# A change to a kernel

A Trainium2 kernel in raw Bass. Each change is traced through the code before it is run; then its result is given, and at the end why.

## The inputs

From the reference program:

~~~python
D_MODEL = 1024
BATCH = 1
SEQ = 512
DEPTH = 1
M_HEADS = 4
M_HEAD_DIM = 128
M_WIDTH = M_HEADS * M_HEAD_DIM
CONV_W = 4
CHUNK = 128
A_HEADS = 8
A_HEAD_DIM = 64
A_WIDTH = A_HEADS * A_HEAD_DIM
DIL_PATTERNS = ((128, 1), (512, 4), (2048, 16))
N_BUCKETS = 32
MAX_DISTANCE = 2048
MIX_WIDTH = M_WIDTH + A_WIDTH
IN_SIZES = (M_WIDTH, M_WIDTH, M_WIDTH, M_HEADS, M_HEADS, A_WIDTH, A_WIDTH, A_WIDTH)
IN_COLS = 3 * M_WIDTH + 2 * M_HEADS + 3 * A_WIDTH
PEER_HEADS = 8
N_KEYS = 128
N_EXPERTS = N_KEYS * N_KEYS
PEER_QDIM = 256
PEER_TOPK = 16
PEER_BLOCK = 128
EPS = 1e-6
DEPTH_2 = 2
CTX_LEN = 256
GRID_W = 64
N_MIXERS = 3
HEAD_DIM = 64
N_HEADS = D_MODEL // HEAD_DIM
N_KV_HEADS = max(1, N_HEADS // 4)
NA_WIN_H = 8
NA_WIN_W = 16
NA_QCOLS = 16
NA_KCOLS = NA_QCOLS + NA_WIN_W
SWA_RADIUS = 128
Q_BLOCK = 128
ROPE_THETA = 10000.0
D_FF = ((8 * D_MODEL // 3 + 127) // 128) * 128
CONV_W_2 = 3
RMS_EPS = 1e-6
NEG_INF = -1e30
N_LAYERS_NA = (DEPTH_2 + N_MIXERS - 1) // N_MIXERS
def setup_inputs(seed=0):
    out = dict(first_inputs(seed))
    for name, value in second_inputs(seed + 1).items():
        if name != "x":
            out[name + "_2"] = value
    return out
def setup_inputs(seed=0):
    import zlib
    import numpy as np
    out = dict(_drawn_inputs(seed))
    spreads = {}
    factors = {'norm1_g': 3.17,
     'conv_b': 4.444,
     'ig_b': 64.0,
     'mh_norm_g': 7.935,
     'skip_m': 8.0,
     'qn_g': 8.0,
     'kn_g': 8.0,
     'norm2_g': 8.0,
     'w_query': 4.022,
     'sub_keys1': 4.097,
     'sub_keys2': 4.085,
     'expert_u': 4.453,
     'expert_v': 4.028,
     'g_attn_2': 8.0,
     'g_ffn_2': 7.183,
     'na_g_q_2': 8.0,
     'na_g_k_2': 8.0,
     'na_rpb_2': 6.71,
     'swa_g_q_2': 8.0,
     'swa_g_k_2': 21.662,
     'swa_sink_2': 8.0,
     'ffn_conv_b_2': 7.74}
    for name, (base, spread) in spreads.items():
        noise = np.random.default_rng([zlib.crc32(name.encode()), seed]).standard_normal(out[name].shape)
        drawn = base * np.exp(spread * noise) if base else spread * noise
        out[name] = jnp.asarray(drawn.astype(out[name].dtype))
    for name, factor in factors.items():
        out[name] = (out[name] * factor).astype(out[name].dtype)
    return out
~~~

## The kernel

This version passes the check below. Parts that the changes do not touch are left out, as marked.

~~~python
import numpy as np
import concourse.bass as bass
from concourse import mybir
F32 = mybir.dt.float32
U32 = mybir.dt.uint32
FR = mybir.dt.float32r
ALU = mybir.AluOpType
ACT = mybir.ActivationFunctionType
AX_X = mybir.AxisListType.X
P = 128
BANK = 512
D = 1024
KD = D // P
SEQ = 512
CTX = 256
TOK = SEQ + CTX
TILES = SEQ // P
ALL_TILES = TOK // P
EPS = 1e-6
NEG = -1e30
RING = 4
# ... lines 22 to 40 left out
LAYERS = 2
MODS = 6 * KD
# ... lines 43 to 50 left out
    out, at = {}, 0
# ... lines 52 to 60 left out
H_HIGH = 10240
BIG = H_HIGH + KD * TOK
H_LOW = 47064
FREE = BIG + 3 * KD * TOK
class Chain:
    def __init__(self, sem):
        self.sem, self.n = sem, 0
# ... lines 68 to 71 left out
    def restart(self, eng):
        eng.sem_clear(self.sem)
        self.n = 0
class Signal:
    def __init__(self, sem):
        self.sem, self.base = sem, 0
    def at(self, n):
        return n + self.base
class Core:
    def __init__(self, nc):
# ... lines 82 to 84 left out
        self.psum = nc.alloc_psum_tensor("psum", [P, 8, BANK], F32)
        self.dve = Chain(nc.alloc_semaphore("vector_done"))
        self.act = Chain(nc.alloc_semaphore("scalar_done"))
        self.weights_in = [Signal(nc.alloc_semaphore(f"weights_in{r}")) for r in range(RING)]
        self.product_done = Signal(nc.alloc_semaphore("product_done"))
        self.bank_read = Signal(nc.alloc_semaphore("bank_read"))
        self.xT = self.place("xT", 0, KD, TOK)
# ... lines 92 to 94 left out
        self.gain = self.place("gain", 8512, 2, KD)
        self.v_context = self.place("v_context", H_LOW - CTX, CTX)
        self.h_high = self.place("h_high", H_HIGH, KD, TOK, dtype=FR)
        self.h_low = self.place("h_low", H_LOW, KD, TOK, dtype=FR)
        self.w_high, self.w_low, self.x_high, self.x_low = (self.shared(s) for s in ("w_high", "w_low", "x_high", "x_low"))
    def place(self, name, at, *shape, dtype=F32, rows=P):
        n = int(np.prod(shape))
        assert at + n <= SBUF_FLOATS, (name, at + n, SBUF_FLOATS)
        return self.nc.alloc_sbuf_tensor_at(name, [rows, *shape], dtype, offset=SBUF_START + 4 * at)
    def sem(self, name):
        return self.nc.alloc_semaphore(name)
# ... lines 106 to 109 left out
    def par(self, name, i=0, n=1):
        return self.params[:, bass.ds(i + PARAMS[name][0], n)]
    def const(self, name, rows=P):
        at, n = CONSTS[name]
        return self.consts[0:rows, at:at + n]
PIECES = ((0, SEQ), (SEQ, CTX))
class Loads:
    def __init__(self, k, t):
        self.k, self.t = k, t
        self.x_in = [k.shared(f"chunk_in{c}") for c in range(KD)]
        self.tables_in, self.context_in = k.sem("tables_in"), k.sem("context_in")
    def x(self, sp):
        for c in range(KD):
            sp.dma_start(self.k.xT[:, c, 0:SEQ], self.t["xT"][:, c, :]).then_inc(self.x_in[c].sem, 16)
    def tables(self, act):
        act.dma_start(self.k.consts[:, :], self.t["consts"]).then_inc(self.tables_in, 16)
        act.dma_start(self.k.params[:, :], self.t["params"]).then_inc(self.tables_in, 16)
    def context(self, act):
        act.dma_start(self.k.xT[:, :, SEQ:TOK], self.t["ctxT"]).then_inc(self.context_in, 16)
# ... lines 129 to 135 stand in the diff
        assert buffers or at != PICKS_AT or PICKS_AT + (n + 1) * self.width <= H_HIGH
        self.squared, self.added, self.sum_ready = (k.shared(s) for s in ("squares_squared", "squares_added", "norm_sum_ready"))
    def slot(self, c):
        return self.acc if c == 0 else self.sq[(c - 1) % len(self.sq)]
    def square(self, act, c):
        if c > len(self.sq):
            act.wait_ge(self.added.sem, self.added.at(c - len(self.sq)))
        pieces = self.pieces if c == KD - 1 else ((0, self.width),)
        for t0, n in pieces:
            self.nc.scalar.activation(self.slot(c)[:, t0:t0 + n], self.k.xT[:, c, t0:t0 + n], ACT.Square).then_inc(self.squared.sem, 1)
    def add(self, pool, c):
        pool.wait_ge(self.squared.sem, self.squared.at(c + 1))
# ... lines 148 to 153 stand in the diff
            for i, (c, ready, count) in enumerate(parts):
                pe.wait_ge(ready.sem, ready.at(count))
                self.nc.tensor.matmul(self.k.psum[:, 0, 0:n], self.k.const("ones"), self.slot(c)[:, t0:t0 + n], start=(i == 0), stop=False)
            pe.wait_ge(self.added.sem, self.added.at(KD - 1 - self.direct))
            self.nc.tensor.matmul(self.k.psum[:, 0, 0:n], self.k.const("ones"), self.acc[:, t0:t0 + n], start=False, stop=True).then_inc(self.sum_ready.sem, 1)
            return
        pe.wait_ge(self.added.sem, self.added.at(KD - 1 - self.direct))
        for i, (t0, n) in enumerate(self.pieces):
            self.nc.tensor.matmul(self.k.psum[:, i, 0:n], self.k.const("ones"), self.acc[:, t0:t0 + n], start=True, stop=False)
        for c in range(KD - self.direct, KD):
            for i, (t0, n) in enumerate(self.pieces):
                pe.wait_ge(self.squared.sem, self.squared.at(c + 1 + (i if c == KD - 1 else 0)))
                mm = self.nc.tensor.matmul(self.k.psum[:, i, 0:n], self.k.const("ones"), self.slot(c)[:, t0:t0 + n], start=False, stop=(c == KD - 1))
# ... lines 167 to 173 stand in the diff
    nc.tensor.matmul(bank, w_high, x_low, start=False, stop=False)
    return nc.tensor.matmul(bank, w_low, x_high, start=False, stop=last)
class Ahead:
    def __init__(self, k, w, k_chunks, raw_at, split_at, parts=1, left=None, last=False, exact=False, pieces=1):
        k.names += 1
        self.pieces = pieces
        self.k, self.nc, self.w, self.parts, self.kp, self.split_at = k, k.nc, w, parts, k_chunks // parts, split_at
        self.last, self.exact, self.first = last, exact, int(exact)
        size = self.kp * P
        split_at = [split_at + i * size for i in range(4)] if isinstance(split_at, int) else split_at
# ... lines 184 to 187 left out
        self.left = left and [None] * self.first + list(left)
        self.raw = [k.place(f"ahead_raw{k.names}_{r}", at, self.kp, P) for r, at in enumerate(raw_at)]
        self.high, self.low = ([k.place(f"ahead_{s}{k.names}_{r}", split_at[2 * i + r], self.kp, P, dtype=FR) for r in range(2)]
                               for i, s in enumerate(("high", "low")))
        self.loaded = [k.shared(f"ahead_in{r}") for r in range(self.n)]
        self.rounded, self.ready = k.shared("ahead_high"), k.shared("ahead_low")
        self.at = [s.base for s in self.loaded], self.rounded.base, self.ready.base
        for s, n in [(s, 16) for s in self.loaded] + [(s, (self.n - self.first) * pieces) for s in (self.rounded, self.ready)]:
            s.base += n
    def load(self, sp, split=0, last_runs=0):
# ... lines 198 to 215 left out
    def wait(self, pool):
        pool.wait_ge(self.ready.sem, self.at[2] + (self.n - self.first) * self.pieces)
# ... lines 218 to 224 stand in the diff
    n_raw = RING // parts
    raw = [k.place(f"w_raw{k.names}_{r}", at + r * kp * P, kp, P) for r in range(n_raw)]
    split_at = at + n_raw * kp * P if split_at is None else split_at
    done = 0 if ahead is None else ahead.n
    assert ahead is None or (ahead.split_at == split_at and ahead.kp == kp)
    total = n_chunks * parts
    w_high, w_low = (ahead.high, ahead.low) if ahead else (
        [k.place(f"w_{s}{k.names}_{r}", split_at + (2 * i + r) * kp * P, kp, P, dtype=FR) for r in range(2)] for i, s in enumerate(("high", "low")))
    per = RING // parts
    passes = n_chunks // per
    n_pieces = len(pieces)
    width = sum(n for _, n in pieces)
    assert passes * per == n_chunks and kp * parts == k_chunks
    exact = int(norm is not None)
# ... lines 239 to 244 stand in the diff
            norm.loads.x(sp)
        def load(it, r):
            sp.wait_ge(k.w_low.sem, k.w_low.at(it * RING + (r + 1)))
            if exact and not ahead and r == 0 and not isinstance(it, int):
                sp.wait_ge(k.product_done.sem, k.product_done.at(n_pieces))
# ... lines 250 to 274 left out
    def _(act):
# ... lines 276 to 313 left out
        if sums:
            for it in range(passes):
                for r in range(RING):
                    if it * RING + r + 2 < total:
                        round_weights(it, r + 2)
                        if it * RING + r + 2 == total - 1:
# ... lines 320 to 330 stand in the diff
                for r in range(RING):
                    round_weights(it, r + 2)
# ... lines 333 to 342 left out
    def _(pool):
# ... lines 344 to 347 left out
        def subtract_ahead():
            if then:
                for r in range(then.first, then.n):
                    then.subtract(pool, r)
# ... lines 352 to 355 left out
        pool.sem_inc(k.w_low.sem, n_raw + unsplit)
        if sums:
            for it in range(passes):
# ... lines 359 to 369 stand in the diff
            return
        for r in range(unsplit, RING):
# ... lines 372 to 379 left out
    def _(pe):
        def chunk(it, r):
# ... lines 382 to 385 left out
            for bank, (t0, n) in zip(banks(r), pieces):
                for c in range(kp):
                    kc = part * kp + c
# ... lines 389 to 393 left out
        def chunk_exact():
            if ahead:
                ahead.wait_exact(pe)
            else:
# ... lines 398 to 408 stand in the diff
            for r in range(1, RING):
                chunk(0, r)
            if passes > 1:
                with pe.Fori(0, passes - 1) as before:
# ... lines 413 to 418 stand in the diff
                    chunk(it, r)
        if sums:
# ... lines 421 to 426 stand in the diff
        if side:
            side.free_ring(dve)
        if norm:
            norm.vector(dve)
        elif full is not None:
            for c in range(k_chunks):
                dve.wait_ge(k.x_high.sem, k.x_high.at(c + 1))
                nc.vector.tensor_tensor(low[:, c, 0:width], full[:, c, 0:width], high[:, c, 0:width].bitcast(F32), ALU.subtract
# ... lines 435 to 440 stand in the diff
                late = 1 if sums and r == RING - 1 else 0
                if side:
                    side.vector(dve, it, r, 0, len(side.jobs) - late)
                dve.wait_ge(k.product_done.sem, k.product_done.at((it * RING + (r + 1)) * n_pieces))
                epilogue(dve, it, r // parts, banks(r))
                if side and late:
# ... lines 447 to 454 stand in the diff
        norm.count()
# ... lines 456 to 464 left out
class Modulation:
    def __init__(self, k, t, jobs, cond_at, at, small_at=None, first_bank=None):
        small_at = at + MOD_RING * D if small_at is None else small_at
        self.k, self.nc, self.jobs, self.w, self.c = k, k.nc, jobs, t["w_mod"], t["cond"]
# ... lines 469 to 473 left out
        self.sums = k.place(f"mod_sums{k.names}", small_at + D // 2, len(jobs), 2)
# ... lines 475 to 477 left out
        first, step, _ = self.jobs[i]
# ... lines 479 to 516 left out
def newton(k, dve, y, half, t):
    nc = k.nc
# ... lines 519 to 534 stand in the diff
        self.exact_ready = self.h_ready if self.shift is None else self.sq_ready
    def squares(self, act):
        if self.loads:
            self.nc.scalar.preload_act_table_set("natural_log_exp_and_others")
            for c in range(KD):
                act.wait_ge(self.loads.x_in[c].sem, self.loads.x_in[c].at(16))
# ... lines 541 to 549 stand in the diff
            else:
                act.wait_ge(self.sum_ready.sem, self.sum_ready.at(i + 1))
                nc.scalar.activation(y, self.k.psum[:, i, 0:n], ACT.Ln, bias=self.k.const("eps"), scale=1.0 / D).then_inc(self.v_ready.sem, 1)
            act.wait_ge(self.v_ready.sem, self.v_ready.at(i + 1))
# ... lines 554 to 568 stand in the diff
        k = self.k
        if not self.loads:
            return
        pe.wait_ge(self.loads.tables_in, 32)
        (t0, n), = self.pieces
        for c in range(KD):
# ... lines 575 to 598 stand in the diff
    def count(self):
        n = len(self.pieces)
# ... lines 601 to 608 left out
def stage_rows(k, w, n_blocks, width, tiles, out, at, beside=(), n_banks=8, step=BANK, loaded=None, loaded_raw=()):
# ... lines 610 to 615 left out
    high, low = ([k.place(f"rows_{s}{k.names}_{r}", at + (RING * i + r) * step, step, dtype=FR) for r in range(RING)]
                 for i, s in ((1, "high"), (2, "low")))
# ... lines 618 to 698 left out
    def __init__(self, k):
        self.pT = k.place("projT", BIG, 16, SEQ)
        self.v_aug = k.place("v_aug", 24576, UNITS, P + 1)
        self.va = k.place("va", 26640, CHUNKS, BANK)
        self.gates = k.place("gates", 28688, CHUNKS, 2 * M_HEADS)
        self.cT = k.place("convT", FIRST_ROWS_AT + 3 * RING * FIRST_WIDTH, M_HEADS, SEQ)
        self.w_qk = k.place("w_qk", 45992, 2, M_HEADS, P)
        self.mixT = k.place("mixT", H_HIGH, KD, SEQ)
# ... lines 707 to 712 left out
        at = PICKS_AT
        rows = []
# ... lines 715 to 802 left out
            nc.tensor.matmul(self.sum_line, k.const("ones")[:, 0:1], self.lf[:, :], start=True, stop=True)
# ... lines 804 to 901 left out
    at = FIRST_ROWS_AT + 3 * RING * FIRST_WIDTH + M_HEADS * SEQ
# ... lines 903 to 905 left out
    (carried, first_state, states_ready, spread, weighted, scored, products_ready, num_summed, num_taken, squared, mean_ready, y_ready, h_ready, h_turned) = (
        k.sem("m_" + s) for s in ("carried", "first_state", "states_ready", "spread", "weighted", "scored", "products_ready", "num_summed", "num_taken",
                                  "squared", "mean_ready", "y_ready", "h_ready", "h_turned"))
# ... lines 909 to 1032 left out
            def refine(g):
                c = slice(groups[g][0] * M_HEADS, groups[g][1] * M_HEADS)
                dve.wait_ge(y_ready, g + 1)
                newton(k, dve, y[:, c], mean[:, c], work[:, c])
                V(dve, nc.vector.tensor_tensor(y[:, c], y[:, c], den[:, c], ALU.mult))
# ... lines 1038 to 1088 left out
        self.k, self.nc, self.jobs, self.n_slots, self.queries = k, k.nc, jobs, n_slots, queries
        self.n, self.groups = len(jobs), len(jobs) // GROUP
        self.width = max(sum(n for _, n in pieces) for _, pieces, _ in jobs)
        self.pieces = max((pieces for _, pieces, _ in jobs), key=len)
# ... lines 1093 to 1098 left out
        self.rows = self.nc.dram_tensor(f"{name}_factors", (P, w), F32)
        self.squared_act, self.squared_dve, self.summed, self.mean_ready, self.y_ready, self.y_done, self.y_out, self.scaled = (
            k.shared("head_norm_" + s) for s in ("squared", "y_split", "summed", "v_ready", "y_ready", "y_rounded", "spread_loaded", "scaled"))
        self.spread_in = [k.shared(f"chunk_in{i}") for i in range(n_slots)]
    def squared(self, j):
        x, pieces, _ = self.jobs[j]
# ... lines 1105 to 1126 left out
        for half in range(2):
# ... lines 1128 to 1152 left out
        for i, (t0, n) in enumerate(self.pieces):
# ... lines 1154 to 1199 left out
        self.tables_in, self.rel_ready, self.line_summed, self.line_ready, self.line_out, self.skew_out, self.skew_in = (k.shared("table_" + s).sem for s in (
            "in", "first_ready", "summed", "last_ready", "line_out", "skew_out", "skew_in"))
# ... lines 1202 to 1232 left out
    def vector(self, dve, s):
        if s == 1:
            dve.wait_ge(self.tables_in, 32)
            nc = self.nc
            nc.vector.memset(self.rel[N_BUCKETS:N_BUCKETS + 1, :], 1.0).then_inc(self.rel_ready, 1)
            dve.wait_ge(self.line_summed, 1)
            nc.vector.tensor_scalar(self.line[:, 0:SEQ], self.k.psum[0:DIL_HEADS, 7, 0:SEQ], -1.0, None, ALU.mult)
            nc.vector.tensor_scalar(self.line[:, SEQ:self.LENGTH], self.k.psum[0:DIL_HEADS, 6, 0:P], -1.0, None, ALU.mult).then_inc(self.line_ready, 1)
# ... lines 1241 to 1244 left out
    def __init__(self, q, keys, bias, values, out, opens=0, stores=(), sinks=None, heads_masked=0):
        self.q, self.keys, self.bias, self.values, self.out = q, keys, bias, values, out
        self.opens, self.stores, self.sinks, self.heads_masked = opens, stores, sinks, heads_masked
        self.counts = [n for _, n in keys[0]]
        self.n_keys = sum(self.counts)
        self.n_columns = self.n_keys + (sinks is not None)
        self.tiles = self.n_keys // P
def stage_attention(k, name, pairs, scores_at, turned_at, stat_at, then, then_at, sink=None, table=None, then_after=0):
# ... lines 1253 to 1266 left out
    bank = lambda half, part, m: k.psum[:, 2 * half + part, 0:m]
# ... lines 1268 to 1417 left out
W_OUT_SPLIT = 32896
# ... lines 1419 to 1431 left out
    ahead = Ahead(k, t["w_out"], KD, 48000, W_OUT_SPLIT, pieces=2)
    stage_attention(k, "dil", pairs, [37000 + i * TOK for i in range(6)], FIRST_ROWS_AT, PICKS_AT, ahead, (8, 12))
    return ahead
def add_to_x(k, gate, pieces, per=RING):
    def epilogue(dve, it, r, banks):
        for i, ((t0, n), bank) in enumerate(zip(pieces, banks)):
            x = k.xT[:, bass.ds(it * per + r, 1), t0:t0 + n].rearrange("p o y -> p (o y)")
            k.nc.vector.scalar_tensor_tensor(x, bank, gate(it * per + r, i), x, ALU.mult, ALU.add).then_inc(k.bank_read.sem, 1)
    return epilogue
def copy_to(k, place, pieces):
    def epilogue(dve, it, r, banks):
        for i, bank in enumerate(banks):
            k.nc.vector.tensor_copy(place(it, r, i), bank).then_inc(k.bank_read.sem, 1)
    return epilogue
def one(buf, c, t0, n):
    return buf[:, bass.ds(c, 1), t0:t0 + n].rearrange("p o y -> p (o y)")
LATENT = ((0, SEQ),)
def first_block(k, t, upto=99):
# ... lines 1450 to 1454 left out
    width = FIRST_WIDTH
    def parts(b, i):
        at = 0
        for place, n in ((f.gates[:, i, :], 2 * M_HEADS), *((f.v_aug[:, i * M_HEADS + h, 0:P], P) for h in range(M_HEADS)), (f.va[:, i, :], BANK)):
# ... lines 1459 to 1469 left out
    stage_rows(k, t["w_projV"], 3, width, TILES, parts, FIRST_ROWS_AT, (table, heads, cell), 5, width)
    stage_mlstm(k, f, cell)
# ... lines 1472 to 1487 stand in the diff
        self.gates = k.nc.dram_tensor("gates_dram", (PLANES, N_KEYS, N_KEYS, GATE_TOK), F32).ap()
# ... lines 1489 to 1508 left out
FIND_DOTS = sum(len(x) for x in SEARCH_DOTS) + (len(FIND_TILES) - 1) * PEER_HEADS
DOT_CHUNKS = GATE_CHUNKS + 2
PICK_KEYS_AT, PICK_U_AT = BIG + 2 * N_KEYS * GATE_TOK, 44760
NA_QK_SPLIT = 42496
# ... lines 1513 to 1517 left out
MOD_COLS = 8
# ... lines 1519 to 1522 left out
    left = PICKS - FIND_DOTS
# ... lines 1524 to 1534 left out
    first = n = 0
    last = False
    def __init__(self, k, t):
        self.t = t
        self.keys = k.place("pick_keys", PICK_KEYS_AT, 2 * PEER_HEADS, N_KEYS)
        self.u_raw = [k.place(f"pick_u_raw{r}", PICK_U_AT + r * D, KD, N_KEYS) for r in range(2)]
        self.keys_in = k.sem("pick_keys_in")
        self.u_in = [k.sem(f"pick_u_in{r}") for r in range(2)]
# ... lines 1543 to 1556 left out
        self.slot = [j % U_RING for j in range(PICKS)] + [j % V_RING for j in range(PICKS)]
        self.turns = [self.slot[:j + 1].count(r) for j, r in enumerate(self.slot)]
    def freed(self, j):
        before = [i for i in range(j) if self.slot[i] == self.slot[j]]
# ... lines 1561 to 1641 left out
    def gate(self, dve, c):
        r, i = c % 4, c // VALUE_PAIR
        dve.wait_ge(self.p_in[r], 16 * (c // 4 + 1) + self.chunks_before)
        dve.wait_ge(self.g_in[i % 2], 16 * (i // 2 + 1 + (i % 2 == 0)))
        by_gate = lambda x: x[:, :].rearrange("p (b t) -> p b t", t=GATE_TOK)
        self.nc.vector.tensor_tensor(by_gate(self.a_full[r]), by_gate(self.p_slot[r]), self.g_quad[i % 2][:, :, c % VALUE_PAIR, :], ALU.mult).then_inc(self.gated, 1)
# ... lines 1648 to 1656 left out
def stage_experts(k, t, f, early, b, rows, then):
# ... lines 1658 to 1718 left out
    with nc.Block() as block:
# ... lines 1720 to 1793 left out
            def chunk(c):
                pe.wait_ge(u_split, c + 1)
                if c >= 2:
                    pe.wait_ge(gelu_done, c - 1)
                for d in range(KD):
                    mm = split_product(nc, k.psum[:, 5 + c % 2, 0:DENSE], u_high[c % 2][:, d, :], u_low[c % 2][:, d, :],
                                       f.h_high[:, d, 0:DENSE], f.h_low[:, d, 0:DENSE], d == 0, d == KD - 1)
                mm.then_inc(pre_done, 1)
# ... lines 1802 to 1889 left out
            def chunk(c):
                if c + 2 < N_KEYS:
                    round_u(c + 2)
                act.wait_ge(pre_done, c + 1)
                if c >= 2:
                    act.wait_ge(gelu_out[c % 2], 16 * (c // 2))
                nc.scalar.activation(gelu[c % 2][:, :], k.psum[:, 5 + c % 2, 0:DENSE], ACT.Gelu).then_inc(gelu_done, 1)
                act.wait_ge(gelu_done, c + 1)
                act.dma_start(f.gelu[c], gelu[c % 2][:, :]).then_inc(gelu_out[c % 2], 16)
# ... lines 1899 to 1944 left out
        def _(dve):
# ... lines 1946 to 2079 left out
            for i, c in enumerate((KD - 3, KD - 2)):
# ... lines 2081 to 2083 left out
                nc.vector.tensor_tensor(summed_of, summed_of, sums.slot(c)[:, :], ALU.add).then_inc(paired.sem, 1)
    sums.count()
# ... lines 2086 to 2097 stand in the diff
    ahead = Ahead(k, t["na_qk"], KD, H_LOW, NA_QK_SPLIT, exact=True)
    stage_experts(k, t, f, early, values, rows, ahead)
    return ahead
class Layer:
    def __init__(self, k, i):
        self.qk = k.place(f"qk{i}", BIG, 2 * KD, TOK)
        self.q = self.qk[:, 0:KD, :]
        self.key = self.qk[:, KD:2 * KD, :]
# ... lines 2106 to 2117 stand in the diff
    def __init__(self, k, t, tab):
        self.k, self.nc, self.rows, self.tab = k, k.nc, t["rpb_rows"], tab
        self.loaded = [k.sem(f"na_table_in{i}") for i in range(len(self.GROUPS))]
        self.cleared, self.masked = k.sem("na_table_cleared"), k.sem("na_heads_masked")
# ... lines 2122 to 2148 left out
    def vector(self, dve, s):
        pass
# ... lines 2151 to 2160 left out
NA_O_AT, NA_O_SPLIT = BIG + KD * TOK, FREE
# ... lines 2162 to 2204 left out
SWA_SPLIT, SWA_O_SPLIT = FREE - 40, FREE + 10 * TOK
# ... lines 2206 to 2234 left out
    def place(self, n):
        return self.b.key[:, n, :] if n < self.n_keys else self.b.q[:, n - self.n_keys, :]
    def square_slot(self, n):
        return self.slots[n] if n < self.n_keys else self.squares[n % GROUP]
    def banks(self, n):
        if n < self.n_keys:
            return [self.k.psum[:, 2 * n + i, 0:m] for i, (_, m) in enumerate(PIECES)]
        return [self.k.psum[:, n % GROUP, :]]
# ... lines 2243 to 2285 left out
    def sum(self, pe, g):
        pe.wait_ge(self.squared.sem, self.squared.at(GROUP * (g + 1)))
        pe.wait_ge(self.taken.sem, self.taken.at(self.n_keys))
        heads = self.k.const("heads")[:, HEADS_AT_ONCE - 2:2 * HEADS_AT_ONCE - 2]
        for (t0, m), bank in zip(self.pieces(GROUP * g), self.sum_banks(g)):
            for j in range(GROUP):
                mm = self.nc.tensor.matmul(bank[HEADS_AT_ONCE * j:HEADS_AT_ONCE * (j + 1), :], heads, self.square_slot(GROUP * g + j)[:, t0:t0 + m], start=True, stop=True)
        mm.then_inc(self.summed.sem, 1)
# ... lines 2294 to 2298 left out
    def refine(self, dve, g):
        w = self.width(GROUP * g)
        dve.wait_ge(self.y_ready.sem, self.y_ready.at(g + 1))
        newton(self.k, dve, self.y[:, 0:w], self.v[:, 0:w], self.u[:, 0:w])
        dve.sem_inc(self.y_done.sem, 1)
# ... lines 2304 to 2496 left out
FFN_RAW = (H_LOW - 2 * RING * D, BIG + (FF_CHUNKS + 4) * SEQ)
FFN_SPLITS = tuple(at + RING * D for at in FFN_RAW)
DOWN_SIZE = D_FF // 2
DOWN_SPLIT = H_LOW - 4 * DOWN_SIZE
HOLE_CHUNK = 4
# ... lines 2502 to 2504 left out
DOWN_SQUARES = HOLE_AT + DOWN_SIZE + (FF_CHUNKS - HOLE_CHUNK) * TOK
class Split:
    def __init__(self, first, n, second):
        self.first, self.n, self.second = first, n, second
# ... lines 2509 to 2515 stand in the diff
    at = BIG + FF_CHUNKS * width
# ... lines 2517 to 2519 left out
    def epilogue(dve, it, r, banks):
        pair, gate = r // 2, r % 2
# ... lines 2522 to 2541 left out
    last = layer == LAYERS - 1
    name = f"ffn_down{layer}"
    if last:
        down_ahead = Ahead(k, t[name], FF_CHUNKS, FFN_SPLITS[layer] + RING * D, DOWN_SPLIT, 2)
    else:
# ... lines 2547 to 2553 stand in the diff
    if last:
        high, next_ahead, sums = k.place(f"ffn_high{layer}", FFN_RAW[layer], FF_CHUNKS, width, dtype=FR), Store(k, out), None
    else:
        high = Split(k.place("ffn_high_first", at, HOLE_CHUNK, width, dtype=FR), HOLE_CHUNK,
                     k.place("ffn_high_second", HOLE_AT + DOWN_SIZE, FF_CHUNKS - HOLE_CHUNK, width, dtype=FR))
        next_ahead = Ahead(k, t["swa_k"], KD, (DOWN_RAW,), SWA_SPLIT, left=(1,), last=True, exact=True)
        sums = Squares(k, pieces, DOWN_SQUARES)
    with nc.Block() as block:
        product(k, block, t[name], KD, FF_CHUNKS, pieces, high, low, H_HIGH if last else DOWN_RAW,
                add_to_x(k, lambda c, i: mod_col(k, layer, 5, c, i), pieces, RING // 2), full=act_T, parts=2, split_at=DOWN_SPLIT if last else DOWN_PLACES,
                sums=sums, ahead=down_ahead, then=next_ahead)
    return next_ahead
class Store:
    first = n = 0
    last = False
    def __init__(self, k, out):
        self.k, self.out, self.stored = k, out, k.sem("stored")
    def load(self, sp, split, last_runs):
        k = self.k
        for c in range(KD):
            sp.wait_ge(k.bank_read.sem, k.bank_read.at(RING // 2 + c + 1))
            sp.dma_start(self.out[:, c, :], k.xT[:, c, 0:SEQ]).then_inc(self.stored, 16)
# ... lines 2576 to 2587 stand in the diff
    return np.where((kc >= start) & (kc < start + 16), 0, -NEG)
def constants():
    f = np.float32
    p, x = np.arange(P)[:, None], np.arange(P)[None, :]
    parts = dict(
# ... lines 2593 to 2625 left out
    def rows(v):
        return np.broadcast_to(v.reshape(1, -1), (P, v.size))
# ... lines 2628 to 2679 left out
~~~

## The check

Each version is built for the chip and then run in the instruction-level simulator with its race detector on. The run must end, and the outputs must be finite and agree with the reference within bounds. A version can fail by a data race, a semaphore race, a deadlock, NaN or inf, wrong values, a read of memory that it has not written, or a refusal by the build. The simulator fills memory that was never written with NaN and refuses most reads of bytes that still belong to an earlier tile. The race detector takes semaphore waits and drains, with what follows from them, as order. Queue order serves between TensorE's matmuls and transposes, except in the row-tile case below; on another engine it does not order a compute instruction's write after an earlier compute instruction's read, whatever the distance. It also counts as data races, when nothing orders them, two engines on one PSUM bank and 32-partition quadrant, reads included; two matmuls from different row tiles of one tiling mode into one bank and quadrant; and two Pool instructions in which different Q7 cores both read or both write the same 16 partitions, the cores being counted from each operand's start partition. A wait on an engine's compute instruction covers its earlier compute instructions. Most reads of SBUF or PSUM bytes last written under another tensor's name are refused, padding included.

## Change 1, to the kernel above

~~~diff
--- before.py
+++ after.py
@@ -129,7 +129,7 @@
 class Squares:
     def __init__(self, k, pieces, at=PICKS_AT, buffers=None, direct=1):
         k.names += 1
-        self.k, self.nc, self.pieces, self.width, self.direct = k, k.nc, pieces, sum(n for _, n in pieces), direct
+        self.k, self.nc, self.pieces, self.width, self.direct, self.tail = k, k.nc, pieces, sum(n for _, n in pieces), direct, False
         n = buffers or (2 if self.width <= SEQ else 1)
         self.acc = k.place(f"squares_sum{k.names}", at, self.width)
         self.sq = [k.place(f"squares{k.names}_{i}", at + (i + 1) * self.width, self.width) for i in range(n)]
@@ -148,6 +148,25 @@
         if c > 1:
             pool.wait_ge(self.added.sem, self.added.at(c - 1))
         self.nc.gpsimd.tensor_tensor(self.acc[:, :], self.acc[:, :], self.slot(c)[:, :], ALU.add).then_inc(self.added.sem, 1)
+    def split_last(self):
+        self.tail = True
+        self.at_squared, self.at_added = self.squared.base, self.added.base
+    def square_piece(self, act, c, i):
+        before = c - len(self.sq)
+        act.wait_ge(self.added.sem, self.at_added + (before if before < KD - 2 else KD - 2 + i))
+        t0, n = self.pieces[i]
+        self.nc.scalar.activation(self.slot(c)[:, t0:t0 + n], self.k.xT[:, c, t0:t0 + n], ACT.Square).then_inc(self.squared.sem, 1)
+    def add_piece(self, pool, i):
+        pool.wait_ge(self.squared.sem, self.at_squared + KD - 1 + 2 * i)
+        pool.wait_ge(self.added.sem, self.at_added + KD - 3)
+        t0, n = self.pieces[i]
+        self.nc.gpsimd.tensor_tensor(self.acc[:, t0:t0 + n], self.acc[:, t0:t0 + n], self.slot(KD - 2)[:, t0:t0 + n], ALU.add).then_inc(self.added.sem, 1)
+    def total_piece(self, pe, i):
+        t0, n = self.pieces[i]
+        pe.wait_ge(self.added.sem, self.at_added + KD - 2 + i)
+        self.nc.tensor.matmul(self.k.psum[:, i, 0:n], self.k.const("ones"), self.acc[:, t0:t0 + n], start=True, stop=False)
+        pe.wait_ge(self.squared.sem, self.at_squared + KD + 2 * i)
+        self.nc.tensor.matmul(self.k.psum[:, i, 0:n], self.k.const("ones"), self.slot(KD - 1)[:, t0:t0 + n], start=False, stop=True).then_inc(self.sum_ready.sem, 1)
     def total(self, pe, parts=None):
         if parts:
             (t0, n), = self.pieces
@@ -167,7 +186,7 @@
                 if c == KD - 1:
                     mm.then_inc(self.sum_ready.sem, 1)
     def count(self):
-        for s, n in ((self.squared, KD - 1 + len(self.pieces)), (self.added, KD - 1 - self.direct)):
+        for s, n in ((self.squared, KD - 1 + len(self.pieces) + self.tail), (self.added, KD - 1 - self.direct + self.tail)):
             s.base += n
 def split_product(nc, bank, w_high, w_low, x_high, x_low, first, last):
     nc.tensor.matmul(bank, w_high, x_high, start=first, stop=False)
@@ -218,7 +237,7 @@
     def wait_exact(self, pe):
         pe.wait_ge(self.loaded[0].sem, self.at[0][0] + 16)
 def product(k, block, w, n_chunks, k_chunks, pieces, high, low, at, epilogue, scalar=None, full=None, norm=None, parts=1,
-            split_at=None, side=None, sums=None, ahead=None, then=None):
+            split_at=None, side=None, sums=None, ahead=None, then=None, tail=None):
     nc = k.nc
     k.names += 1
     kp = k_chunks // parts
@@ -239,6 +258,15 @@
     assert not exact or parts == 1 and (ahead is None or ahead.exact)
     def banks(r):
         return [k.psum[:, r // parts * n_pieces + i, 0:n] for i, (_, n) in enumerate(pieces)]
+    late_pieces = tail.pieces if tail else ()
+    late_count = {step: (total - 2) * n_pieces + i + 1 for i, step in enumerate(((KD - 2, 0), (KD - 1, 0), (KD - 2, 1), (KD - 1, 1)))}
+    extra = 4 - 2 * n_pieces if tail else 0
+    if tail:
+        assert parts == 1 and n_chunks == KD and not then.last and sums.pieces == late_pieces and len(late_pieces) == 2
+        sums.split_last()
+    def late_bank(c, i):
+        t0, n = late_pieces[i]
+        return banks(c % per)[i] if n_pieces == 2 else k.psum[:, c % per, t0:t0 + n]
     @block.sync
     def _(sp):
         if norm and norm.loads:
@@ -320,11 +348,18 @@
                             round_ahead(False)
                     if r % parts == parts - 1:
                         c = it * per + r // parts
+                        if tail and c >= n_chunks - 2:
+                            continue
                         if c == n_chunks - 1:
                             round_ahead(True)
                         act.wait_ge(k.bank_read.sem, k.bank_read.at((per + c + 1) * n_pieces))
                         sums.square(act, c)
             nc.scalar.preload_act_table_set("natural_log_exp_and_others")
+            if tail:
+                for c, i in ((KD - 2, 0), (KD - 1, 0), (KD - 2, 1)):
+                    act.wait_ge(k.bank_read.sem, k.bank_read.at(per * n_pieces + late_count[c, i]))
+                    sums.square_piece(act, c, i)
+                tail.head_scalar(act)
             return
         if passes > 1:
             with act.Fori(0, passes - 1) as it:
@@ -359,11 +394,16 @@
                 for r in range(RING):
                     if it * RING + r >= done:
                         weights_low(it, r)
-                    if it * RING + r == total - 1 and not (then and then.last):
+                    if it * RING + r == total - 1 and not (then and then.last) and not tail:
                         subtract_ahead()
                     c = it * per + r // parts - 2
                     if r % parts == parts - 1 and c > 0:
                         sums.add(pool, c)
+            if tail:
+                sums.add_piece(pool, 0)
+                subtract_ahead()
+                sums.add_piece(pool, 1)
+                return
             sums.add(pool, n_chunks - 2)
             if then and then.last:
                 subtract_ahead()
@@ -398,11 +438,33 @@
                 pe.wait_ge(k.weights_in[0].sem, k.weights_in[0].at(16))
             pe.wait_ge(k.bank_read.sem, k.bank_read.at(n_pieces))
             weights = ahead.raw[0] if ahead else raw[0]
+            if norm.sums:
+                for i, (t0, n) in enumerate(norm.pieces):
+                    bank = banks(0)[i] if n_pieces == 2 else k.psum[:, 0, t0:t0 + n]
+                    for c in range(k_chunks):
+                        norm.wait_exact(pe, i, c)
+                        mm = nc.tensor.matmul(bank, weights[:, c, :], norm.h[:, c, t0:t0 + n], start=(c == 0), stop=(c == k_chunks - 1))
+                        if i == 0 and c == EARLY:
+                            norm.sums.total_piece(pe, 1)
+                    if i == 1 or n_pieces == 2:
+                        mm.then_inc(k.product_done.sem, 1)
+                return
             for i, (bank, (t0, n)) in enumerate(zip(banks(0), pieces)):
                 for c in range(k_chunks):
                     norm.wait_exact(pe, i, c)
                     mm = nc.tensor.matmul(bank, weights[:, c, :], norm.h[:, c, t0:t0 + n], start=(c == 0), stop=(c == k_chunks - 1))
                 mm.then_inc(k.product_done.sem, 1)
+        def late_part(c, i, first, end):
+            t0, n = late_pieces[i]
+            for kc in range(first, end):
+                mm = split_product(nc, late_bank(c, i), w_high[c % 2][:, kc, :], w_low[c % 2][:, kc, :], high[:, kc, t0:t0 + n], low[:, kc, t0:t0 + n],
+                                   kc == 0, kc == k_chunks - 1)
+            if end == k_chunks:
+                mm.then_inc(k.product_done.sem, 1)
+        def late_chunk(c):
+            pe.wait_ge(k.w_low.sem, k.w_low.at(n_raw + c + 1))
+            pe.wait_ge(k.bank_read.sem, k.bank_read.at((c + 1) * n_pieces))
+            late_part(c, 0, 0, k_chunks)
         if norm:
             norm.tensor(pe)
             chunk_exact()
@@ -413,6 +475,18 @@
                     it = before + 1
                     for r in range(RING):
                         chunk(it, r)
+        elif tail:
+            for c in range(KD - 2):
+                chunk(c // RING, c % RING)
+            aside = k_chunks // 2 if n_pieces == 1 else 0
+            late_chunk(KD - 2)
+            if aside:
+                late_part(KD - 2, 1, 0, aside)
+            late_chunk(KD - 1)
+            late_part(KD - 2, 1, aside, k_chunks)
+            sums.total_piece(pe, 0)
+            late_part(KD - 1, 1, 0, k_chunks)
+            return
         else:
             with pe.Fori(0, passes) as it:
                 for r in range(RING):
@@ -421,6 +495,8 @@
             sums.total(pe)
     @block.vector
     def _(dve):
+        if norm and norm.sums:
+            norm.finish_x(dve)
         if ahead:
             dve.wait_ge(k.bank_read.sem, k.bank_read.at(0))
         dve.sem_inc(k.bank_read.sem, per * n_pieces)
@@ -435,6 +511,23 @@
                                         ).then_inc(k.x_low.sem, 1)
         if side:
             side.vector_first(dve)
+        if tail:
+            def add_late(c, i):
+                tail.add_x(dve, k.product_done.at(late_count[c, i]), c, i, late_bank(c, i))
+            k.dve.restart(dve)
+            for c in range(KD - 2):
+                if side:
+                    side.vector(dve, c // RING, c % RING, 0, len(side.jobs))
+                dve.wait_ge(k.product_done.sem, k.product_done.at((c + 1) * n_pieces))
+                epilogue(dve, c // RING, c % RING, banks(c % RING))
+            for c in (KD - 2, KD - 1):
+                if side:
+                    side.vector(dve, c // RING, c % RING, 0, len(side.jobs))
+                add_late(c, 0)
+            add_late(KD - 2, 1)
+            tail.head_vector(dve)
+            tail.left = k.product_done.at(late_count[KD - 1, 1]), late_bank(KD - 1, 1), k.bank_read.at(per * n_pieces + late_count[KD - 1, 1])
+            return
         with dve.Fori(0, passes) as it:
             k.dve.restart(dve)
             for r in range(parts - 1, RING, parts):
@@ -447,8 +540,8 @@
                     side.vector(dve, it, r, len(side.jobs) - late, len(side.jobs))
     for s in k.weights_in[0:n_raw]:
         s.base += 16 * passes * parts
-    k.product_done.base += n_chunks * parts * n_pieces
-    k.bank_read.base += (n_chunks + per) * n_pieces
+    k.product_done.base += n_chunks * parts * n_pieces + extra
+    k.bank_read.base += (n_chunks + per) * n_pieces + extra
     k.w_high.base += n_chunks * parts
     k.w_low.base += n_chunks * parts + n_raw
     if norm:
@@ -519,16 +612,20 @@
     k.dve(dve, nc.vector.tensor_tensor(t, y, y, ALU.mult))
     k.dve(dve, nc.vector.tensor_tensor(t, t, half, ALU.mult))
     k.dve(dve, nc.vector.scalar_tensor_tensor(y, t, 1.5, y, ALU.add, ALU.mult))
+HALVES_T = ((0, SEQ // 2), (SEQ // 2, SEQ // 2))
+EARLY = 2
 class Norm:
-    def __init__(self, k, pieces, gain, shift=None, first=None, loads=None, v_context=None, split=None):
+    def __init__(self, k, pieces, gain, shift=None, first=None, loads=None, v_context=None, split=None, sums=None, gate=None, h_at=BIG, y_at=BIG + KD * TOK):
         self.k, self.nc, self.pieces, self.gain, self.shift, self.first = k, k.nc, pieces, gain, shift, first
         self.loads, self.v_context = loads, v_context
         self.high, self.low = split or (k.h_high, k.h_low)
         k.names += 1
         self.width = sum(n for _, n in pieces)
         self.sq = k.place(f"norm_sq{k.names}", BIG, KD, TOK)
-        self.h = k.place(f"norm_h{k.names}", BIG, KD, TOK)
-        self.v, self.y, self.u = (k.place(f"norm_{x}{k.names}", BIG + (KD + i) * TOK, TOK) for i, x in enumerate("vyu"))
+        self.sums, self.gate, self.left = sums, gate, None
+        pitch = self.width if sums else TOK
+        self.h = k.place(f"norm_h{k.names}", h_at, KD, pitch)
+        self.v, self.y, self.u = (k.place(f"norm_{x}{k.names}", y_at + i * pitch, pitch) for i, x in enumerate("vyu"))
         self.sq_ready, self.sum_ready, self.v_ready, self.y_ready, self.h_ready = (
             k.shared(f"norm_{x}") for x in ("sq_ready", "sum_ready", "v_ready", "y_ready", "h_ready"))
         assert not (self.loads and self.shift)
@@ -541,9 +638,34 @@
                 self.nc.scalar.activation(self.sq[:, c, 0:self.width], self.k.xT[:, c, 0:self.width], ACT.Square).then_inc(self.sq_ready.sem, 1)
     def from_context(self, i):
         return self.v_context is not None and i == len(self.pieces) - 1
+    def add_x(self, dve, done, c, i, bank):
+        k, (t0, n) = self.k, self.pieces[i]
+        x = k.xT[:, c, t0:t0 + n]
+        dve.wait_ge(k.product_done.sem, done)
+        k.nc.vector.scalar_tensor_tensor(x, bank, self.gate(c, i), x, ALU.mult, ALU.add).then_inc(k.bank_read.sem, 1)
+    def finish_x(self, dve):
+        done, bank, _ = self.left
+        self.add_x(dve, done, KD - 1, 1, bank)
+    def head_vector(self, dve):
+        if self.first:
+            self.first(dve)
+        self.refine(dve, 0)
+        self.rows(dve, 0, 0, EARLY)
+    def head_scalar(self, act):
+        self.factor_piece(act, 0)
+        self.add_shift(act, 0, 0, EARLY)
     def factor(self, act):
+        if self.sums:
+            act.wait_ge(self.k.bank_read.sem, self.left[2])
+            self.sums.square_piece(act, KD - 1, 1)
+            self.add_shift(act, 0, EARLY, KD)
+            self.factor_piece(act, 1)
+            return
+        for i in range(len(self.pieces)):
+            self.factor_piece(act, i)
+    def factor_piece(self, act, i):
         nc = self.nc
-        for i, (t0, n) in enumerate(self.pieces):
+        for t0, n in self.pieces[i:i + 1]:
             y = self.y[:, t0:t0 + n]
             if self.from_context(i):
                 nc.scalar.activation(y, self.v_context, ACT.Ln).then_inc(self.v_ready.sem, 1)
@@ -554,15 +676,19 @@
             nc.scalar.activation(y, y, ACT.Exp, scale=-0.5).then_inc(self.y_ready.sem, 1)
     def scalar(self, act):
         k, nc = self.k, self.nc
-        if self.shift is not None:
-            for i, (t0, n) in enumerate(self.pieces):
-                for c in range(KD):
-                    act.wait_ge(self.h_ready.sem, self.h_ready.at(i * KD + c + 1))
-                    h = self.h[:, c, t0:t0 + n]
-                    nc.scalar.activation(h, h, ACT.Identity, bias=self.shift(i, c)).then_inc(self.exact_ready.sem, 1)
+        for i in range(1 if self.sums else 0, len(self.pieces)):
+            self.add_shift(act, i, 0, KD)
         for c in range(KD):
             act.wait_ge(self.exact_ready.sem, self.exact_ready.at((len(self.pieces) - 1) * KD + c + 1))
             nc.scalar.activation(self.high[:, c, 0:self.width], self.h[:, c, 0:self.width], ACT.Copy).then_inc(k.x_high.sem, 1)
+    def add_shift(self, act, i, first, end):
+        if self.shift is None:
+            return
+        t0, n = self.pieces[i]
+        for c in range(first, end):
+            act.wait_ge(self.h_ready.sem, self.h_ready.at(i * KD + c + 1))
+            h = self.h[:, c, t0:t0 + n]
+            self.nc.scalar.activation(h, h, ACT.Identity, bias=self.shift(i, c)).then_inc(self.exact_ready.sem, 1)
     def wait_exact(self, pe, i, c):
         pe.wait_ge(self.exact_ready.sem, self.exact_ready.at(i * KD + c + 1))
     def tensor(self, pe):
@@ -575,24 +701,36 @@
             pe.wait_ge(self.sq_ready.sem, self.sq_ready.at(c + 1))
             mm = self.nc.tensor.matmul(k.psum[:, 0, 0:n], k.const("ones"), self.sq[:, c, t0:t0 + n], start=(c == 0), stop=(c == KD - 1))
         mm.then_inc(self.sum_ready.sem, 1)
+    def refine(self, dve, i):
+        k, nc, (t0, n) = self.k, self.nc, self.pieces[i]
+        half, y = self.v[:, t0:t0 + n], self.y[:, t0:t0 + n]
+        if self.from_context(i):
+            k.dve(dve, nc.vector.tensor_scalar(half, self.v_context, -0.5, None, ALU.mult))
+        else:
+            dve.wait_ge(self.v_ready.sem, self.v_ready.at(i + 1))
+            k.dve(dve, nc.vector.tensor_scalar(half, k.psum[:, i, 0:n], -0.5 / D, -0.5 * EPS, ALU.mult, ALU.add))
+        dve.wait_ge(self.y_ready.sem, self.y_ready.at(i + 1))
+        newton(k, dve, y, half, self.u[:, t0:t0 + n])
+    def rows(self, dve, i, first, end):
+        t0, n = self.pieces[i]
+        for c in range(first, end):
+            self.nc.vector.scalar_tensor_tensor(self.h[:, c, t0:t0 + n], self.k.xT[:, c, t0:t0 + n], self.gain(i, c), self.y[:, t0:t0 + n], ALU.mult, ALU.mult
+                                                ).then_inc(self.h_ready.sem, 1)
     def vector(self, dve):
         k, nc, pieces = self.k, self.nc, self.pieces
         w = self.width
-        if self.first:
-            self.first(dve)
-        if self.loads:
-            dve.wait_ge(self.loads.tables_in, 32)
-        for i, (t0, n) in enumerate(pieces):
-            half, y = self.v[:, t0:t0 + n], self.y[:, t0:t0 + n]
-            if self.from_context(i):
-                k.dve(dve, nc.vector.tensor_scalar(half, self.v_context, -0.5, None, ALU.mult))
-            else:
-                dve.wait_ge(self.v_ready.sem, self.v_ready.at(i + 1))
-                k.dve(dve, nc.vector.tensor_scalar(half, k.psum[:, i, 0:n], -0.5 / D, -0.5 * EPS, ALU.mult, ALU.add))
-            dve.wait_ge(self.y_ready.sem, self.y_ready.at(i + 1))
-            newton(k, dve, y, half, self.u[:, t0:t0 + n])
-            for c in range(KD):
-                nc.vector.scalar_tensor_tensor(self.h[:, c, t0:t0 + n], k.xT[:, c, t0:t0 + n], self.gain(i, c), y, ALU.mult, ALU.mult).then_inc(self.h_ready.sem, 1)
+        if self.sums:
+            self.rows(dve, 0, EARLY, KD)
+            self.refine(dve, 1)
+            self.rows(dve, 1, 0, KD)
+        else:
+            if self.first:
+                self.first(dve)
+            if self.loads:
+                dve.wait_ge(self.loads.tables_in, 32)
+            for i in range(len(pieces)):
+                self.refine(dve, i)
+                self.rows(dve, i, 0, KD)
         for c in range(KD):
             dve.wait_ge(k.x_high.sem, k.x_high.at(c + 1))
             nc.vector.tensor_tensor(self.low[:, c, 0:w], self.h[:, c, 0:w], self.high[:, c, 0:w].bitcast(F32), ALU.subtract).then_inc(k.x_low.sem, 1)
@@ -1472,16 +1610,18 @@
     ahead = stage_dilated(k, t, f, tab)
     query_ahead = Ahead(k, t["w_query"], KD, 43008, FREE + RING * D, exact=True)
     with k.nc.Block() as block:
-        high, low = k.place("mix_high", BIG, KD, SEQ, dtype=FR), k.place("mix_low", BIG + KD * SEQ, KD, SEQ, dtype=FR)
-        product(k, block, t["w_out"], KD, KD, LATENT, high, low, BIG + 2 * KD * SEQ, add_to_x(k, lambda c, i: 1.0, LATENT), full=f.mixT, sums=Squares(k, LATENT),
-                split_at=W_OUT_SPLIT, ahead=ahead, then=query_ahead)
-    return query_ahead
+        high, low = k.place("mix_high", 28672, KD, SEQ, dtype=FR), k.place("mix_low", BIG + KD * SEQ, KD, SEQ, dtype=FR)
+        squares = Squares(k, HALVES_T)
+        norm = Norm(k, HALVES_T, lambda i, c: k.par("norm2_g", c), split=(k.place("peer_h_high", H_HIGH, KD, SEQ, dtype=FR), k.place("peer_h_low", H_LOW, KD, SEQ, dtype=FR)),
+                    sums=squares, gate=lambda c, i: 1.0, y_at=H_HIGH + KD * SEQ)
+        product(k, block, t["w_out"], KD, KD, LATENT, high, low, BIG + 2 * KD * SEQ, add_to_x(k, lambda c, i: 1.0, LATENT), full=f.mixT, sums=squares,
+                split_at=W_OUT_SPLIT, ahead=ahead, then=query_ahead, tail=norm)
+    return query_ahead, norm
 class Peer:
-    def __init__(self, k):
+    def __init__(self, k, norm):
         self.qT = k.place("peer_qT", BIG, 2 * PEER_HEADS, SEQ)
         self.picks = k.place("picks", PICKS_AT, 3, DENSE)
-        self.h_high = k.place("peer_h_high", H_HIGH, KD, SEQ, dtype=FR)
-        self.h_low = k.place("peer_h_low", H_LOW, KD, SEQ, dtype=FR)
+        self.h_high, self.h_low = norm.high, norm.low
         self.row_ring = [k.place(f"peer_row{r}", at, D) for r, at in enumerate((H_HIGH + KD * SEQ, H_HIGH + KD * SEQ + D, H_LOW + KD * SEQ, H_LOW + KD * SEQ + D,
                                                                               NA_QK_SPLIT, NA_QK_SPLIT + D))]
         self.gelu = k.nc.dram_tensor("gelu_dram", (N_KEYS, N_KEYS, DENSE), F32).ap()
@@ -2086,12 +2226,12 @@
     paired.base += 2
     for s, n in ((b.a_high_ready, N_KEYS), (b.a_low_ready, N_KEYS), (b.done, N_KEYS - 1), (cond_in, 16), (cond_ready, 1)):
         s.base += n
-def peer(k, t, ahead):
-    f = Peer(k)
+def peer(k, t, ahead, norm):
+    f = Peer(k, norm)
     early = PickAhead(k, t)
     with k.nc.Block() as block:
         product(k, block, t["w_query"], 2 * PEER_HEADS, KD, LATENT, f.h_high, f.h_low, FREE,
-                copy_to(k, lambda it, r, i: one(f.qT, it * RING + r, 0, SEQ), LATENT), norm=Norm(k, LATENT, lambda i, c: k.par("norm2_g", c), split=(f.h_high, f.h_low)),
+                copy_to(k, lambda it, r, i: one(f.qT, it * RING + r, 0, SEQ), LATENT), norm=norm,
                 side=Modulation(k, t, ((2 * KD, 1, 2),), 24832, 26880, first_bank=4), ahead=ahead, then=early)
     values = Values(k, t, f)
     rows = Rows(k, t, f)
@@ -2106,12 +2246,12 @@
         self.v = k.place(f"v_rows{i}", BIG + 2 * KD * TOK, ALL_TILES, D)
 def mod_col(k, layer, which, c, piece):
     return k.modT[:, bass.ds(c + (layer * MODS + which * KD), 1), piece]
-def modulated_norm(k, layer, name, first, pieces, v_context=None):
+def modulated_norm(k, layer, name, first, pieces, v_context=None, conds=(0, 1), **others):
     def gains(dve):
         j = layer * MODS + (first + 1) * KD
-        for i in range(len(pieces)):
+        for i in sorted({conds[n] for n in range(len(pieces))}):
             k.dve(dve, k.nc.vector.scalar_tensor_tensor(k.gain[:, i, :], k.modT[:, j:j + KD, i], 1.0, k.par(name, layer * KD, KD), ALU.add, ALU.mult))
-    return Norm(k, pieces, lambda i, c: k.gain[:, i, c:c + 1], lambda i, c: mod_col(k, layer, first, c, i), gains, v_context=v_context)
+    return Norm(k, pieces, lambda i, c: k.gain[:, conds[i], c:c + 1], lambda i, c: mod_col(k, layer, first, c, conds[i]), gains, v_context=v_context, **others)
 class NaTable:
     GROUPS = ((0, 2), (2, 4), (4, 8), (8, NA_HEADS))
     PAIRS = ALL_TILES
@@ -2509,7 +2649,7 @@
     def __getitem__(self, at):
         rows, c, columns = at
         return self.first[rows, c, columns] if c < self.n else self.second[rows, c - self.n, columns]
-def conv_ffn(k, t, layer, pieces, ahead, out=None):
+def conv_ffn(k, t, layer, pieces, ahead, norm=None, out=None):
     nc = k.nc
     width = sum(n for _, n in pieces)
     act_T = k.place(f"ffn_act{layer}", BIG, FF_CHUNKS, width)
@@ -2547,7 +2687,7 @@
         down_ahead = Ahead(k, t[name], FF_CHUNKS, (FFN_RAW[layer],), DOWN_PLACES, 2, left=(2,))
     with nc.Block() as block:
         product(k, block, t[f"ffn_up{layer}"], 2 * FF_CHUNKS, KD, pieces, k.h_high, k.h_low, FFN_RAW[layer], epilogue, silu,
-                norm=modulated_norm(k, layer, "g_ffn", 3, pieces), ahead=ahead, then=down_ahead)
+                norm=norm or modulated_norm(k, layer, "g_ffn", 3, pieces), ahead=ahead, then=down_ahead)
     for s in (conv_done, silu_done):
         s.base += FF_CHUNKS
     low = k.place(f"ffn_low{layer}", BIG, FF_CHUNKS, width, dtype=FR)
@@ -2576,12 +2716,12 @@
         sp.wait_ge(self.stored, 16 * KD)
 def build(nc, t, out):
     k = Core(nc)
-    ahead = first_block(k, t)
-    ahead = peer(k, t, ahead)
+    ahead, norm = first_block(k, t)
+    ahead = peer(k, t, ahead, norm)
     ahead = na_layer(k, t, 0, ahead)
     ahead = conv_ffn(k, t, 0, PIECES, ahead)
     ahead = swa_layer(k, t, 1, ahead)
-    conv_ffn(k, t, 1, LATENT, ahead, out)
+    conv_ffn(k, t, 1, LATENT, ahead, None, out)
 def outside_window():
     qc, kc = np.arange(P)[:, None] % GRID_W, np.arange(GRID_W)[None]
     start = np.clip(qc - 8, 0, GRID_W - 16)
~~~

### Trace

1. Hunks in order.
 - `Squares`: a `tail` flag, `split_last`, `square_piece`, `add_piece`, `total_piece`. They touch `acc`, two `sq` slots, PSUM banks 0 and 1, and semaphores `squared`, `added`, `sum_ready`. `count` grows by one for `squared` and `added`.
 - `product`: `tail` argument, `late_count`, `extra`, `late_bank`.
 - ACT: chunks 6 and 7 leave the loop; three half squares and `head_scalar` follow.
 - Pool: two half adds around `subtract_ahead`.
 - PE: exact chunk with two pieces and `total_piece(pe, 1)`; `late_part` and `late_chunk`; the tail branch unrolled.
 - DVE: `finish_x`; a tail branch with `add_late`, `head_vector`, `tail.left`. Bases grow by `extra`.
 - `Norm`: `refine`, `rows`, `factor_piece`, `add_shift` split out; `h_at`, `y_at`, pitch.
 - `first_block`, `Peer`, `peer`: mix_high moves to 28672; the norm passes between blocks. `modulated_norm`, `conv_ffn`, `build`: plumbing.

2. Does any moved buffer overlap a live one? BIG = 10240 + 8·768 = 16384. mixT is 10240..14336; v, y and u take 14336..15872; norm.h takes 16384..20480; mix_low 20480..24576; w_raw 24576..28672; mix_high 28672..32768; the w_out split starts at 32896. They are disjoint, and moving mix_high frees the place that norm.h takes early. The names `peer_h_high` and `peer_h_low` are now placed once and shared through `norm.high, norm.low`, so writer and reader use one name.

3. Are the `Squares` counts right? Whole squares 0 to 5 give `squared` = 6. Then (6,0) gives 7, (7,0) 8, (6,1) 9, (7,1) 10, and `KD - 1 + 2 + 1` is 10. Pool adds 1 to 5 give `added` = 5; the pieces give 6 and 7, and `KD - 1 - 1 + 1` is 7. `add_piece` waits squared 7 and 9, added 5. `total_piece` waits added 6 and 7, squared 8 and 10. Each names the needed increment.

4. Is a square slot overwritten early? Slot(6) is `sq[1]`, shared with slot(4); the wait is added ≥ 4, which is add(4). Slot(7) is `sq[0]`, shared with slot(5); the wait is added ≥ 5, which is add(5). Closed.

5. Product counts for w_out: n_pieces = 1, total = 8. `late_count` gives (6,0) = 7, (7,0) = 8, (6,1) = 9, (7,1) = 10. PE finishes late parts in that order, so `product_done` reaches 10 = 8 + `extra` 2. `bank_read` is 4 + 6 + 3 = 13 at the end of the block, and `finish_x` makes it 14 = 12 + 2, the next base. The next block's `dve.wait_ge(k.bank_read.sem, k.bank_read.at(0))` follows `finish_x`, so xT[7] second half is ordered before `rows(dve, 1, 0, KD)`.

6. Can the tail deadlock? PE runs (6,0), half of (6,1), (7,0), the rest of (6,1), then `total_piece(pe, 0)`, which needs squared 8 and added 6. Those need bank_read 11 and 12, hence product_done 7 and 8, already issued. ACT's third square needs bank_read 13, hence product_done 9, issued before `total_piece`. `head_scalar` then waits for sum_ready. No cycle shows. Skipping `round_ahead(True)` concerns left-out lines; no verdict rests on it.

7. Which banks do the late halves use? `late_bank` returns `banks(c % per)[i] if n_pieces == 2 else k.psum[:, c % per, t0:t0 + n]`. Here n_pieces = 1 and per = 4, so chunk 6 is bank 2: half 0 is columns 0..255 (bytes 0..1023), half 1 is columns 256..511 (bytes 1024..2047). Both lie in one 2 KiB bank and on all four quadrants. Chunk 7 is bank 3 in the same way.

8. Does anything hold PE off bank 2 while DVE reads half 0? PE side: `late_chunk(KD - 2)` waits w_low and `k.bank_read.at((c + 1) * n_pieces)` = 7, which is 4 initial increments plus chunks 0 to 2, so it frees bank 2 from chunk 2. Then `late_part(c, 0, 0, k_chunks)` ends with product_done = 7.
 Next comes `aside = k_chunks // 2 if n_pieces == 1 else 0`, which is 4, and `late_part(KD - 2, 1, 0, aside)`: 4·3 = 12 matmuls into bank 2, columns 256..511. `late_part` contains no wait. DVE side: `add_late(6, 0)` waits product_done ≥ 7 and its `scalar_tensor_tensor` reads bank 2, columns 0..255. Its release, bank_read 11, is awaited by ACT only, through `square_piece(6, 0)`. PE therefore writes bank 2 while DVE may read bank 2, with no edge from the read to the writes.

9. Does a later wait order at least the remainder? `late_chunk(7)` waits bank_read.at(8) = 4 + chunks 0 to 3; the half-0 read of chunk 6 is increment 11. So `late_part(KD - 2, 1, aside, k_chunks)` is unordered against that read too. The disjoint columns do not help: the Trainium skill's PSUM page says a TensorE write and a VectorE read on one bank and quadrant collide even at disjoint columns, and that guarding must be by bank × quadrant.

10. Does bank 3 have the same fault? `late_part(KD - 1, 1, 0, k_chunks)` comes after `total_piece(pe, 0)`, which waits squared 8. That square (7,0) waits bank_read 12, the DVE read of (7,0). This one is ordered, as is reuse of bank 0 for the sum: the same chain covers chunk 4's read.

11. The next block: `total_piece(pe, 1)` writes bank 1 while the exact product writes bank 0, both on PE. Within bank 0 `product_done` is raised only after both pieces, so the first epilogue does not read beside a PE write. `chunk(0, 1)` into bank 1 needs the rounded inputs; left-out lines hold those waits. DVE's `refine(1)` read precedes its x_low work. Scalar reads bank 1 for Ln before v_ready, and `refine(1)` waits on that.

12. Weighing: counts, places and cross-block state close on the printed lines. The unclosed place is bank 2 in steps 8 and 9. It needs no rare schedule: PE goes on to the second half immediately as product_done 7 releases DVE into the same bank. The checker counts that as a data race, reads included. The forecast is a PSUM bank conflict between `late_part(KD - 2, 1, ...)` and `add_late(KD - 2, 0)`.

Verdict before the run: it fails with a data race (chance of passing: 5 in 100).

### Result

The version failed with a data race.

~~~text
PsumBankConflict: PSUM bank conflict (core 0): DVE READ(psum) and the earlier PE WRITE(psum) both use PSUM bank 2, partitions 0-31, and nothing orders them: the earlier instruction is PE instruction #1169 and engine DVE is only synchronized with PE instructions through #1157.
Prior Instruction I-3178 :  PE Matmult out=[dt.float32@psum_set+1280:[[4096, 128], [1, 256]]] in=[dt.float32r@mix_high_2793_set+1792:[[4096, 128], [1, 256]], dt.float32r@ahead_low5_0_2060_set+384:[[1024, 128], [1, 128]]] start_tensor_calc=False stop_tensor_calc=False tile_size=(128, 128) tile_position=(0, 0) 
Current Instruction I-3279 : DVE TensorScalarPtr wait:S[product_done]>=119 out=[dt.float32@xT_49_set+4608:[[6144, 128], [1, 256]]] in=[dt.float32@psum_set+1024:[[4096, 128], [1, 256]], 1, dt.float32@xT_49_set+4608:[[6144, 128], [1, 256]]] op0=AluOpType.mult reverse0=False op1=AluOpType.add reverse1=False apply_transpose=False is_tensor_scalar_addr=False is_scalar_tensor_tensor=True is_tensor_tensor_scan=False negate_second_output=False  update:S[bank_read]++1
~~~

## Trying a fix

Step 8 found this: PE's psum_set+1280 is bank 2, column 256, `late_part(KD - 2, 1, 0, aside)`; DVE's psum_set+1024 is `add_late(KD - 2, 0)`. PE #1158 to #1169 are the twelve unordered matmuls. Half (6,1) needs its own bank; 6 lies outside `banks` and the sums.

~~~diff
--- before.py
+++ after.py
@@ -267,5 +267,6 @@
     def late_bank(c, i):
         t0, n = late_pieces[i]
-        return banks(c % per)[i] if n_pieces == 2 else k.psum[:, c % per, t0:t0 + n]
+        aside_bank = per if (c, i) == (KD - 2, 1) else 0
+        return banks(c % per)[i] if n_pieces == 2 else k.psum[:, c % per + aside_bank, t0:t0 + n]
     @block.sync
     def _(sp):
~~~

PE and DVE both take the place from `late_bank`, so half (6,1) is written and read in bank 6, away from the read of (6,0). Its first matmul has start set, and no count or SBUF place moves. Half (7,1) stays in bank 3, ordered by step 10. The remaining risk is a fault hidden behind this one, in the norm carried into the next block or its left-out waits; it keeps the chance well below certain. Chance of passing: 72 in 100.

The patched version passed the check.

The pass confirms that bank 2 was the place of the conflict and that no later fault stood behind it in this check; the patched version was not run on a chip. The patch cures the fault: half (6,1) is written and read in a bank of its own. It adds no wait, keeps the overlap and takes one more bank. A wait in PE for `bank_read` 11 before that half would also do, at the price of the overlap.

## Why change 1 failed

The rule, in the message and on the Trainium skill's PSUM page: two engines on one bank and quadrant conflict when nothing orders them, even at disjoint columns. In the old kernel this product gave each chunk one bank, which the epilogue read only after its `product_done` wait for that chunk; the lines in which PE waits before reusing a bank are left out.

On a chip an overlap raises `PSUM_COLLISION` and mostly returns wrong data to the reader, so the harm is real; not run there.

The trace in hindsight. Steps 7 and 8 decided it, and they hold: one bank for both halves, then 12 matmuls with no edge from DVE's read of half 0.

Step 9's remainder, kc 4 to 7 of half 1, was also in bank 2 and unordered; the patched version moves it to bank 6 as well. Step 10's view that bank 3 was ordered holds: `total_piece(pe, 0)` waits squared 8, whose square waits bank_read 12. For bank 0 its "same chain" is loose, though the conclusion stands: the first sum matmul comes before the squared 8 wait, and chunk 4's read, bank_read 9, is covered through added 6, squared 7 and bank_read 11.

Step 6 set aside `round_ahead(True)` and step 11 the waits before `chunk(0, 1)`, both on left-out lines. The patched version's pass shows that neither fails this check there.

To carry over. When a change lets two engines work on different parts of a PSUM tile, be it by reads or writes, check that the parts lie in different banks or 32-partition quadrants, or that a semaphore wait orders the two accesses. Disjoint columns do not separate them.
